# A change to a kernel

A Trainium2 kernel in raw Bass. Each change is traced through the code before it is run; then its result is given, and at the end why.

## The inputs

From the reference program:

~~~python
D_MODEL = 2048
BATCH = 1
SEQ = 256
DEPTH = 1
CTX_LEN = 256
GRID_W = 64
MIX_WIDTH = D_MODEL
MLSTM_HEAD_DIM = 128
MLSTM_HEADS = (MIX_WIDTH // 2) // MLSTM_HEAD_DIM
MLSTM_WIDTH = MLSTM_HEADS * MLSTM_HEAD_DIM
MLSTM_CHUNK = 128
DIFF_V_DIM = 128
DIFF_QK_DIM = DIFF_V_DIM // 2
DIFF_HEADS = (MIX_WIDTH - MLSTM_WIDTH) // DIFF_V_DIM
DIFF_WIDTH = DIFF_HEADS * DIFF_V_DIM
ROPE_FREQS = DIFF_QK_DIM // 4
ROPE_BASE = 10000.0
Q_BLOCK = 128
D_FF = 5632
CONV_W = 3
N_MOD = 6
EPS = 1e-6
OFF_MQ = 0
OFF_MK = MLSTM_WIDTH
OFF_MV = 2 * MLSTM_WIDTH
OFF_MO = 3 * MLSTM_WIDTH
OFF_MG = 4 * MLSTM_WIDTH
OFF_DQ = OFF_MG + 4 * MLSTM_HEADS
OFF_DK = OFF_DQ + DIFF_HEADS * 2 * DIFF_QK_DIM
OFF_DV = OFF_DK + DIFF_HEADS * 2 * DIFF_QK_DIM
IN_COLS = OFF_DV + DIFF_WIDTH
DEPTH_2 = 2
ROPE_THETA = 10000.0
GQA_HEADS = 8
GQA_KV_HEADS = 2
GQA_GROUP = GQA_HEADS // GQA_KV_HEADS
GQA_HEAD_DIM = 128
GQA_WIDTH = GQA_HEADS * GQA_HEAD_DIM
MLA_HEADS = 8
MLA_NOPE_DIM = 128
MLA_ROPE_DIM = 64
def setup_inputs(seed=0):
    out = dict(first_inputs(seed))
    for name, value in second_inputs(seed + 1).items():
        if name != "x":
            out[name + "_2"] = value
    return out
def setup_inputs(seed=0):
    import zlib
    import numpy as np
    out = dict(_drawn_inputs(seed))
    spreads = {}
    factors = {'g_pre_mix': 4.003,
     'g_post_mix': 3.4,
     'conv_qk_b': 8.0,
     'g_mlstm': 6.493,
     'lambda_q1': 8.0,
     'lambda_k1': 2.952,
     'lambda_q2': 2.944,
     'g_diff': 4.935,
     'g_pre_ffn': 2.818,
     'g_post_ffn': 3.78,
     'conv_ffn_b': 7.447,
     'ctx_2': 4.299,
     'b_ada_2': 8.0,
     'norm_g_2': 8.0,
     'q_gain_2': 8.0,
     'k_gain_2': 8.0,
     'cq_gain_2': 8.0,
     'ckv_gain_2': 8.0,
     'w_uq_2': 3.735,
     'final_g_2': 2.911}
    for name, (base, spread) in spreads.items():
        noise = np.random.default_rng([zlib.crc32(name.encode()), seed]).standard_normal(out[name].shape)
        drawn = base * np.exp(spread * noise) if base else spread * noise
        out[name] = __import__('jax').numpy.asarray(drawn.astype(out[name].dtype))
    for name, factor in factors.items():
        out[name] = (out[name] * factor).astype(out[name].dtype)
    return out
~~~

## The kernel

This version passes the check below. Parts that the changes do not touch are left out, as marked.

~~~python
import math
from contextlib import ExitStack
import numpy as np
import concourse.bass as bass
from concourse import mybir
F32 = mybir.dt.float32
F32R = mybir.dt.float32r
I32 = mybir.dt.int32
ACT = mybir.ActivationFunctionType
ALU = mybir.AluOpType
AX_X = mybir.AxisListType.X
P = 128
D = 2048
KT = D // P
LAT_TILES = (0, 1)
# ... lines 16 to 20 left out
D_FF = 5632
FF_TILES = D_FF // P
# ... lines 23 to 36 left out
TURN_AFTER = 2
LEAD = 4
LAM_INIT = 0.8 - 0.6 * math.exp(-0.0)
C_IDENT, C_TRIU, C_TRIL = 0, 128, 256
# ... lines 41 to 66 left out
        for at, n in ((C_GROPE, 32), (C_MROPE, 16)):
# ... lines 68 to 76 left out
    def __init__(self, kind, w, ktiles, col, width, tiles, lhs, act, dve, pe=None, pool=None, store=None):
        self.kind, self.w, self.ktiles, self.col, self.width = kind, w, ktiles, col, width
        self.tiles, self.lhs = tiles, lhs
        self.act, self.dve, self.pe, self.pool, self.store = act, dve, pe, pool, store
        self.n_units = ktiles if kind == "F" else (ktiles + UNIT_K - 1) // UNIT_K
# ... lines 82 to 84 left out
        self.both, self.fma, self.prefill = 0, None, None
# ... lines 86 to 89 left out
        self.bank = 0
        self.number = None
        self.leave_after = LEAVE_AFTER
        self.leave_units = None
        self.later = []
# ... lines 95 to 101 left out
def leave_step(steps, at, g):
    if g.leave_units is None:
        return min(at + g.leave_after, len(steps))
    mains = [i for i, (m, _) in enumerate(steps) if i > at and m.kind != "F"]
    return mains[g.leave_units] if g.leave_units < len(mains) else len(steps)
class Phase:
    def __init__(self, steps, side, first, then, hooks):
        self.steps = steps
        self.hooks = hooks
# ... lines 111 to 123 left out
        for at, (g, j) in enumerate(steps):
            if j == g.n_units - 1:
                turn = g.turn_at if g.kind == "F" else min(at + TURN_AFTER, end)
# ... lines 127 to 138 left out
def build(nc, A):
    ctx = ExitStack()
    with ctx:
        def sem(name):
            return ctx.enter_context(nc.semaphore(name))
        BASE = 16512
        KB = 1024
        S0 = BASE
        R0 = S0 + 14144
        H0 = R0 + 64 * KB
        W0 = H0 + 64 * KB
        SPARE = W0 + 64 * KB
        def place(name, shape, at, dt=F32):
            return nc.alloc_sbuf_tensor_at(name, shape, dt, offset=at)
        bank = ctx.enter_context(nc.psum_tensor("bank", [P, 8 * 512], F32))
        banks = [bank[:, 512 * i:512 * i + 512] for i in range(8)]
        at = [S0]
# ... lines 156 to 170 left out
        ident = cst[:, C_IDENT:C_IDENT + P]
# ... lines 172 to 185 left out
        evac_act = sem("evac_act")
        evac_dve = sem("evac_dve")
# ... lines 188 to 217 left out
        dve_order = sem("dve_order")
# ... lines 219 to 224 left out
        conv_in = sem("conv_in")
        conv_out = sem("conv_out")
# ... lines 227 to 274 left out
        def chain(eng, who, ins):
            counts[who] += 1
            ins.then_inc(order[who], 1)
            eng.wait_ge(order[who], counts[who])
# ... lines 279 to 314 left out
        def gemms(mains, sums=(), lead=8, tail=3, rest=4, side=None, first=None, then=None, start=(), hooks=None, hosts=None, prev=(), fill=0, ready=None, late=None, needs=None):
# ... lines 316 to 365 left out
        def aux_dmas(eng, pairs):
            for dst, src in pairs:
                eng.dma_start(dst, src).then_inc(aux_landed, 16)
# ... lines 369 to 384 left out
        def head_norms(dve, parts, stats, scratch, after=None):
# ... lines 386 to 455 left out
        later = [
# ... lines 457 to 468 left out
        V_QKW, V_QKB, V_CQ, V_CKV, V_FFW, V_FFB = 128, 176, (192, 196), (200, 204), 256, 256 + 3 * 88
# ... lines 470 to 472 left out
        def s0_pe(e):
            e.wait_ge(c_landed, 16 * len(c_rows))
            e.transpose(banks[0][:, 0:128], vrows[:, 0, :], ident).then_inc(t_pe, 1)
        def s0_act_loads(e):
            for dst, src in c_rows:
                e.dma_start(dst, src).then_inc(c_landed, 16)
        def s0_act(e):
# ... lines 480 to 483 left out
            e.activation(c_wide[:, :, 0:2], sc_t[:, 0:32].rearrange("p (v k) -> p k v", v=2), ACT.Copy).then_inc(t_act, 1)
# ... lines 485 to 489 left out
        def vec_pe(e):
            e.wait_ge(aux_landed, 16 * len(later))
            for copied in norm_copy:
                e.wait_ge(copied, KT // 2)
            for i, (b, n, _) in enumerate(VB[1:]):
                e.transpose(banks[4 + i][:, 0:n], vrows[0:n, b, :], ident[0:n, 0:n]).then_inc(t_pe, 1)
# ... lines 496 to 512 left out
        def step(who, n=1):
# ... lines 514 to 516 left out
        def mod_groups(w, b, pair, vecs):
            out = []
            for q in range(D // 512):
                for blk, vec in vecs:
# ... lines 521 to 527 left out
                    def act(e, g, i=i):
                        if i >= 2:
                            e.wait_ge(mod_out, i - 1)
                        e.activation(mrow[i % 2][0:32 * MOD_COLS, :], banks[g.bank][0:32 * MOD_COLS, :], ACT.Copy).then_inc(row_ready, 1)
# ... lines 532 to 540 left out
                    def dve(e, g, i=i, vec=vec, q=q):
                        e.wait_ge(mod_out, i + 1)
                        turned = banks[g.bank + 1][:, :].rearrange("p (k r) -> p k r", r=P)
# ... lines 544 to 554 left out
        def sum_groups(w, b, pair, blk, vec=None, both=0, row=None, gain=None):
            out = []
            for half in range(D // FMA_W):
# ... lines 558 to 564 left out
                turned = max(acc_used[a] for a in mine)
# ... lines 566 to 570 left out
                def pool(e, mine=mine, turned=turned, zeroed=zeroed, col=col, row0=row0, half=half):
                    if turned:
                        e.wait_ge(sum_out, turned)
# ... lines 574 to 598 left out
                def pe(e, g, mine=mine):
                    e.wait_ge(fma_done, g.fmas[-1])
                    e.wait_ge(evac_act, g.banks_from.number + 1)
                    e.wait_ge(evac_dve, g.banks_from.number + 1)
                    if g.number:
                        e.wait_ge(sum_evac, g.number)
# ... lines 605 to 618 left out
                def dve(e, g, mine=mine, half=half, row0=row0):
                    e.wait_ge(sum_out, g.number + 1)
# ... lines 621 to 636 left out
                def store(e, g, mine=mine, half=half):
                    e.wait_ge(sum_evac, g.number + 1)
# ... lines 639 to 647 left out
        def gate_load(dst, row, n, need):
            def pool(e):
                e.wait_ge(rows_stored, 16 * need)
                for i in range(n):
                    e.dma_start(dst[:, i, :], gate_rows[row + i:row + i + 1, :].broadcast_to([P, D])).then_inc(gate_landed, 16)
# ... lines 653 to 660 left out
        def norm_join(group0, X, nt, z, tmp, hi, lo, gain, v_shift, v_scale, pre, late, spin):
# ... lines 662 to 664 left out
            segs = [(0, 2 * P, 0)] + ([(2 * P, 4 * P, 1)] if nt == 4 else [])
# ... lines 666 to 668 left out
                def dve(e):
                    if q >= 2:
                        e.wait_ge(norm_tr, kb + 2 * q - 2)
                    for t in range(nt):
                        last = e.tensor_scalar(z[:, q % 2, t, :], X[:, t, 2 * P * q:2 * P * q + 2 * P], tiny[:, 56 + t:57 + t], None, ALU.mult)
                    last.then_inc(norm_rows, 1)
                return dve
            def first_dve(e):
# ... lines 677 to 680 left out
                e.wait_ge(sum_evac, late.number + 1)
# ... lines 682 to 684 left out
            def spin_pe(e):
                before = group0.banks_from
                e.wait_ge(evac_act, before.number + 1)
                e.wait_ge(evac_dve, before.number + 1)
# ... lines 689 to 730 left out
            def hooks(steps):
                def parts(at):
# ... lines 733 to 736 left out
                    for q in range(KT // 2):
                        yield "pe", at(group0, max(q - 1, 0)), turn_pe(q)
                        later = 0 if q < 2 else at(group0, 7) + 1 if q == 7 else at(group0, q + 1)
# ... lines 740 to 748 left out
        def turn_piece(X, tiles, k, hi, lo, scale):
# ... lines 750 to 756 left out
            def act(e, bank):
                e.wait_ge(lat_tr, n)
                e.activation(hi[:, k, 0:w], bank[:, 0:w], ACT.Copy, scale=vecT[:, scale + k:scale + k + 1]).then_inc(lat_hi, 1)
            def dve(e, bank):
                e.wait_ge(lat_hi, n)
                e.scalar_tensor_tensor(lo[:, k, 0:w], bank[:, 0:w], vecT[:, scale + k:scale + k + 1],
                                       hi[:, k, 0:w].bitcast(F32), ALU.mult, ALU.subtract).then_inc(lat_lo, 1)
            return pe, act, dve
        def rows_piece(X, hi, lo):
# ... lines 766 to 771 left out
            def act(e, bank):
                e.wait_ge(lat_tr, n)
                e.activation(hi[:, :], bank[:, :], ACT.Copy).then_inc(lat_hi, 1)
            def dve(e, bank):
                e.wait_ge(lat_hi, n)
                e.tensor_tensor(lo[:, :], bank[:, :], hi[:, :].bitcast(F32), ALU.subtract).then_inc(lat_lo, 1)
            return pe, act, dve
        def turn_join(group0, X, tiles, hi, lo, order, held=0, more=None):
# ... lines 780 to 796 left out
            def hi_act(q):
                def act(e):
                    for i in (2 * q, 2 * q + 1):
                        e.wait_ge(cat_tr, base + i + 1)
                        e.activation(hi[:, 2 * order[q] + i % 2, 0:w], banks[b0 + i % 4][:, 0:w], ACT.Copy).then_inc(cat_hi_done, 1)
                return act
            def lo_dve(q):
                def dve(e):
                    for i in (2 * q, 2 * q + 1):
                        k = 2 * order[q] + i % 2
                        e.wait_ge(cat_hi_done, base + i + 1)
                        e.tensor_tensor(lo[:, k, 0:w], banks[b0 + i % 4][:, 0:w], hi[:, k, 0:w].bitcast(F32),
                                        ALU.subtract).then_inc(cat_lo_done, 1)
                return dve
            def hooks(steps):
                def parts(at):
                    for q in range(KT // 2):
                        yield "pe", at(group0, max(q - 2, 0)), turn_pe(q)
                        later = at(group0, 7) + 1 if q == 7 else at(group0, q + 1)
# ... lines 816 to 822 left out
            def turned(e):
                e.wait_ge(cat_tr, base + KT)
            return hooks, ready, turned
        def act_copies(dst, func=ACT.Copy):
            def act(e, g):
                for j, t in enumerate(g.tiles):
                    if j % 2 == 0:
                        last = e.activation(dst(t), banks[g.bank + j][:, 0:g.width], func)
                last.then_inc(evac_act, 1)
            return act
        def dve_copies(dst):
            def dve(e, g):
                for j, t in enumerate(g.tiles):
                    if j % 2 == 1:
                        last = e.tensor_copy(dst(t), banks[g.bank + j][:, 0:g.width])
                last.then_inc(evac_dve, 1)
            return dve
        def proj(w, ktiles, col, width, tiles, lhs, dst):
            return Group("A", w, ktiles, col, width, tiles, lhs, act_copies(dst), dve_copies(dst))
        def proj_act(w, ktiles, col, width, tiles, lhs, dst):
            def act(e, g):
                for j, t in enumerate(g.tiles):
                    last = e.activation(dst(t), banks[g.bank + j][:, 0:g.width], ACT.Copy)
                last.then_inc(evac_act, 1)
            def dve(e, g):
                e.sem_inc(evac_dve, 1)
            return Group("A", w, ktiles, col, width, tiles, lhs, act, dve)
        a_items, a_heads, a_kheads = [0], [0], [0]
        def attention(nheads, qtiles, key_tiles, comps, scale, q_of, k_of, v_of, out_of, bufs, group=1, pool=None, extra={}, ahead=0, probs_free=None):
# ... lines 852 to 865 left out
            if C == 2:
                q_bank, k_bank, scores_banks, turned, products = banks[7], banks[1], ((2, 3), (4, 5)), (0, 0), (6, 6)
            else:
                q_bank, k_bank, scores_banks, turned, products = banks[0], banks[1], ((2,), (3,)), (4, 5), (6, 7)
# ... lines 870 to 928 left out
            def act_kcopy(e, h):
# ... lines 930 to 932 left out
                e.activation(kT[:, kidx(h) % 2, 0:keys], k_bank[:, 0:keys], ACT.Copy).then_inc(a_kcopy, 1)
# ... lines 934 to 947 left out
            def act_trcopy(e, i):
# ... lines 949 to 952 left out
                e.activation(PT[:, i % 2, 0:keys], banks[turned[i % 2]][:, 0:keys], ACT.Copy).then_inc(a_trcopy, 1)
# ... lines 954 to 1011 left out
        def queries_nope_rope(nq, qn, qr_of, q_hi, q_lo, qr, k_hi, k_lo, kr_hi, kr_lo):
# ... lines 1013 to 1021 left out
            def act(e, h):
                if h >= 2:
                    e.wait_ge(a_scores, ib + (h - 1) * nq)
                e.activation(q_hi[:, h % 2, 0:w], qn[:, h, 0:w], ACT.Copy)
                e.wait_ge(a_prep, hb + h + 1)
                e.activation(qr[:, h % 2, 0:w], q_bank[:, 0:w], ACT.Copy).then_inc(a_qhi, 1)
            def dve(e, h):
                e.wait_ge(a_qhi, sb + h + 1)
                low = qr[64:128, h % 2, 0:w]
                e.tensor_tensor(low, q_bank[64:128, 0:w], low.bitcast(F32), ALU.subtract)
                e.tensor_tensor(q_lo[:, h % 2, 0:w], qn[:, h, 0:w], q_hi[:, h % 2, 0:w].bitcast(F32),
                                ALU.subtract).then_inc(a_qcopy, 1)
# ... lines 1034 to 1040 left out
        def queries_grouped(nq, q_of, k_of, scale, q_hi, q_lo, k_hi, k_lo, k_free):
# ... lines 1042 to 1058 left out
            def act(e, h):
                e.wait_ge(a_prep, hb + h + 1)
                if h % 4 == 0:
                    e.activation(k_hi[:, h // 4, :], k_bank[:, :], ACT.Copy).then_inc(a_khi, 1)
                if h >= 2:
                    e.wait_ge(a_scores, ib + (h - 1) * nq)
                e.activation(q_hi[:, h % 2, 0:w], q_bank[:, 0:w], ACT.Copy, scale=scale).then_inc(a_qhi, 1)
            def dve(e, h):
                if h % 4 == 0:
                    e.wait_ge(a_khi, khb + h // 4 + 1)
                    e.tensor_tensor(k_lo[:, h // 4, :], k_bank[:, :], k_hi[:, h // 4, :].bitcast(F32), ALU.subtract).then_inc(a_kcopy, 1)
                e.wait_ge(a_qhi, sb + h + 1)
                e.scalar_tensor_tensor(q_lo[:, h % 2, 0:w], q_bank[:, 0:w], scale, q_hi[:, h % 2, 0:w].bitcast(F32),
                                       ALU.mult, ALU.subtract).then_inc(a_qcopy, 1)
# ... lines 1073 to 1077 left out
        def layer_attention(qtiles, keys_of, queries, v_of, out_of, bufs, gates, gate_col, gates_out, extra={}, ahead=0, probs_free=None):
# ... lines 1079 to 1087 left out
            score_banks, turned, products = (2, 3), (4, 5), (6, 7)
# ... lines 1089 to 1104 left out
            def pe_scores(e, i):
                h, n = items[i]
                _, c, keys = span_of(i)
# ... lines 1108 to 1152 left out
            def act_trcopy(e, i):
# ... lines 1154 to 1157 left out
                e.activation(PT[:, i % 2, 0:keys], banks[turned[i % 2]][:, 0:keys], ACT.Copy).then_inc(a_trcopy, 1)
# ... lines 1159 to 1220 left out
        hT_hi = place("b1_hT_hi", [P, KT, TOK], H0, F32R)
        hT_lo = place("b1_hT_lo", [P, KT, TOK], H0 + 32 * KB, F32R)
        junk1 = place("b1_junk", [P, D], W0 + 32 * KB)
        tmp1 = place("b1_tmp", [P, 4, TOK], W0 + 40 * KB)
        xT = place("b1_xT", [P, KT, TOK], H0 + 32 * KB)
# ... lines 1226 to 1229 left out
        def start_squares(e):
            for t in range(4):
                start_square(e, t)
            e.sem_inc(norm_sq, 1)
# ... lines 1234 to 1237 left out
            def dve(e):
                e.tensor_scalar(x1[:, t, :], x1[:, t, :], tiny[:, 56 + t:57 + t], None, ALU.mult).then_inc(norm_x, 1)
            return dve
        XB = 6
        def start_turn(k0, k1):
            def pe(e):
                e.wait_ge(norm_x, 4)
                for k in range(k0, k1):
                    if k >= XB:
                        e.wait_ge(norm_copy[k % 2], (k - XB) // 2 + 1)
                    for t in range(4):
                        mm = e.transpose(banks[2 + k % XB][:, P * t:P * t + P], x1[:, t, P * k:P * k + P], ident)
                    mm.then_inc(norm_tr, 1)
            return pe
        def start_copy_act(k):
            def act(e):
                e.wait_ge(norm_tr, k + 1)
                e.activation(xT[:, k, :], banks[2 + k % XB][:, :], ACT.Copy).then_inc(norm_copy[0], 1)
            return act
        def start_copy_dve(k):
            def dve(e):
                e.wait_ge(norm_tr, k + 1)
                e.tensor_copy(xT[:, k, :], banks[2 + k % XB][:, :]).then_inc(norm_copy[1], 1)
            return dve
        def start_scales(q):
            def dve(e):
                sc = modv[:, 1, QK * q:QK * q + QK, :]
                g = vecT[:, V_GMIX + QK * q:V_GMIX + QK * q + QK].unsqueeze(2).broadcast_to([P, QK, 2])
                e.wait_ge(mod_evac_dve, 2 * q + 2)
                e.scalar_tensor_tensor(sc, sc, 1.0, g, ALU.add, ALU.mult).then_inc(norm_mod, 1)
            return dve
        def start_affine(k):
            def act(e):
# ... lines 1271 to 1274 left out
                for c in range(2):
                    s = slice(256 * c, 256 * c + 256)
                    last = e.activation(tmp1[:, k % 4, s], xT[:, k, s], ACT.Identity,
# ... lines 1278 to 1308 left out
        for q in range(2):
            gs.append(proj(w_in, KT, OFF_DQ + 512 * q, 512, LAT_TILES, lhs1,
# ... lines 1311 to 1319 left out
        def drope_dve(e):
            e.wait_ge(evac_act, dk_group.number + 1)
            e.wait_ge(evac_dve, dk_group.number + 1)
            for src in (o1[:, :, 1024:2048], dk[:, :, :]):
                for t in LAT_TILES:
# ... lines 1325 to 1330 left out
                    for half in range(2):
                        for ax in range(2):
                            chain(e, "dve", e.tensor_tensor(
                                r5[:, :, ax, half, :], x5[:, :, ax, 1 - half, :],
                                s4[:, ax, half, :].unsqueeze(1).broadcast_to([P, 16, 16]), ALU.mult))
# ... lines 1336 to 1341 left out
        whole = lambda g: [(g, j) for j in range(g.n_units)]
# ... lines 1343 to 1354 left out
        hooks = {"pe": {}, "act": {}, "dve": {}, "pool": {}}
        def hook(hooks, who, at, what):
            hooks[who].setdefault(at, []).append(what)
# ... lines 1358 to 1361 left out
        for at, k0, k1 in ((9, 0, 6), (12, 6, 12), (15, 12, 16)):
# ... lines 1363 to 1388 left out
        at = len(start) + 8
        hook(hooks, "act", at, vec_act)
        hook(hooks, "dve", at, lam_dve)
        hook(hooks, "pool", len(start) + 1, mods_out)
        for n, m in enumerate(mods):
            m.bank = 0
            m.banks_from = mods[n - 1] if n else None
        dq0.bank, dk0.bank = 2, 4
        for m in mods:
            m.plain = set(range(m.n_units))
        dq1.banks_from, dk1.banks_from = mods[-1], dk0
        gemms([dq1, dk1] + gs[4:6], sums_mix + sums_ffn[0:1], hosts=[(8, 7), (15, 8), (23, 8)], side=(dk_group, drope_dve, 1), then=rows_out, start=start, hooks=hooks, needs=needs)
        bufs1 = (place("b1_qT", [P, 2, 256], W0 + 48 * KB), place("b1_kT", [P, 2, TOK], W0 + 50 * KB),
                 place("b1_P", [P, 2, 2, TOK], W0 + 54 * KB), place("b1_PT", [P, 2, TOK], W0 + 62 * KB))
        attention(HEADS, LAT_TILES, ALL_TILES, 2, 64.0 ** -0.5,
                  lambda h, t: o1[:, t, 1024 + HD * h:1024 + HD * h + HD], lambda h, t: dk[:, t, HD * h:HD * h + HD],
                  lambda h, t: dv[:, t, HD * h:HD * h + HD],
                  lambda h, t: o1[:, t, 1024 + HD * h:1024 + HD * h + HD], bufs1)
        mq = place("b1_mq", [P, 8, 256], W0 + 16 * KB)
        mk = place("b1_mk", [P, 8, TOK], W0 + 24 * KB)
        mv = place("b1_mv", [P, 4, HEADS, HD + 1], W0 + 40 * KB)
# ... lines 1410 to 1430 stand in the diff
                                                           ALU.mult, ALU.add))
                    e.scalar_tensor_tensor(d[:, :, 0:255], u[:, :, 1:256],
                                           vecT[:, w_at + 2 * ntile_feat + f:w_at + 2 * ntile_feat + f + 1],
                                           d[:, :, 0:255], ALU.mult, ALU.add).then_inc(conv_out, 1)
            return n, act_part, dve_part
        def conv_group_qk(col, feat0, dst, tiles, kscale):
            ntok = P * len(tiles)
            n, ap, dp = conv_evac(None, V_QKW, V_QKB, 16, feat0, dst, ntok)
            n_conv[1] += 1
            def act(e, g):
                ap(e, g)
                e.wait_ge(conv_in, 4 * n + 4)
                e.sem_inc(evac_act, 1)
            def rest(e):
                dp(e, g, (2, 3))
                e.wait_ge(conv_out, 4 * n + 4)
                e.sem_inc(evac_dve, 1)
            def silu(js):
                def act(e):
                    e.wait_ge(conv_out, 4 * n + js.stop)
                    last = e.activation(dst[:, js, :], dst[:, js, :], ACT.Silu)
                    if kscale:
                        chain(e, "act", last)
                        last = e.activation(dst[:, js, :], dst[:, js, :], ACT.Copy, scale=HD ** -0.5)
                    last.then_inc(silu_out, 1) if js.stop == 4 else None
                return act
            g = Group("B", w_in, KT, col, 512, tiles, lhs1, act, lambda e, g: dp(e, g, (0, 1)))
            g.later = [("dve", 1, rest), ("act", 1, silu(slice(0, 2))), ("act", 2, silu(slice(2, 4)))]
            return g
        def mq_groups():
            return [conv_group_qk(512 * q, 4 * q, mq[:, 4 * q:4 * q + 4, :], LAT_TILES, False) for q in range(2)]
# ... lines 1462 to 1464 left out
        def gT_act(e, g):
            e.activation(gT[:, :], banks[g.bank][0:32, :], ACT.Copy).then_inc(evac_act, 1)
        def gT_dve(e, g):
            e.sem_inc(evac_dve, 1)
        mg = Group("B", w_in, KT, OFF_MG, 32, ALL_TILES, lhs1, gT_act, gT_dve)
        def mv_copy(q):
            def act(e, g):
                for j in (0, 2):
                    last = e.activation(mv[:, j, 4 * q:4 * q + 4, 0:HD],
                                        banks[g.bank + j][:, :].rearrange("p (h d) -> p h d", d=HD), ACT.Copy)
                last.then_inc(evac_act, 1)
            def dve(e, g):
                for j in (1, 3):
                    last = e.tensor_copy(mv[:, j, 4 * q:4 * q + 4, 0:HD],
                                         banks[g.bank + j][:, :].rearrange("p (h d) -> p h d", d=HD))
                last.then_inc(evac_dve, 1)
            return Group("A", w_in, KT, 2048 + 512 * q, 512, ALL_TILES, lhs1, act, dve)
        def act_only(dst, func):
            def act(e, g):
                for j, t in enumerate(g.tiles):
                    last = e.activation(dst(t), banks[g.bank + j][:, 0:g.width], func)
                last.then_inc(evac_act, 1)
            def dve(e, g):
                e.wait_ge(unit_used, g.units[-1] + 1)
                e.sem_inc(evac_dve, 1)
            return act, dve
        def mo_group(q):
            a, d_ = act_only(lambda t, q=q: mo[:, t, 512 * q:512 * q + 512], ACT.Sigmoid)
            return Group("A", w_in, KT, 3072 + 512 * q, 512, LAT_TILES, lhs1, a, d_)
# ... lines 1494 to 1502 left out
            def act(e):
                for h in range(HEADS):
                    last = e.activation(o1[:, 0, HD * h:HD * h + HD], o1[:, t, 1024 + HD * h:1024 + HD * h + HD], ACT.Square,
                                        accum_out=tiny[:, 8 * t + h:8 * t + h + 1])
                last.then_inc(diff_sq, 1)
                e.wait_ge(diff_sq, t + 1)
# ... lines 1509 to 1514 left out
            def dve(e):
                e.wait_ge(aux_landed, n_aux_gd)
                for h in range(h0, h0 + 4):
                    x = o1[:, t, 1024 + HD * h:1024 + HD * h + HD]
                    last = e.scalar_tensor_tensor(x, x, tiny[:, 16 + 8 * t + h:17 + 8 * t + h], gdb[:, :], ALU.mult, ALU.mult)
                chain(e, "dve", last)
# ... lines 1521 to 1535 left out
        onehot = place("b1_onehot", [HEADS, HEADS, P], H0)
        M_rows = place("b1_M_rows", [HEADS, 2, 2, P], H0 + 18 * KB)
        CH = [(2, 3, 0, 1), (3, 2, 1, 0)]
        EDGE = [P - 1, 0]
        gmb = place("b1_gmb", [P, 1024], H0 + 52 * KB)
        sq = place("b1_sq", [P, HD], H0 + 57 * KB)
# ... lines 1542 to 1545 left out
        def gates_turn_pe(e):
            e.wait_ge(evac_act, mg.number + 1)
            for t in range(4):
                mm = e.transpose(banks[1][:, 32 * t:32 * t + 32], gT[:, P * t:P * t + P], ident[0:32, 0:32])
# ... lines 1550 to 1562 left out
        def gates_rows_pe(e):
            e.wait_ge(t_dve, g_dve + 2)
            for d in range(2):
                for t in range(4):
                    e.matmul(banks[d][0:HEADS, P * t:P * t + P], la[:, 2 * t + d, :], tri[d], start=True, stop=True)
                    mm = e.transpose(banks[2 + d][0:HEADS, P * t:P * t + P], iv[:, 2 * t + d, :], ident)
# ... lines 1569 to 1581 left out
            def dve(e):
                e.tensor_tensor(f[:, :, sh:P], a_[:, :, sh:P], a_[:, :, 0:P - sh], ALU.max)
                e.tensor_copy(f[:, :, 0:sh], a_[:, :, 0:sh])
                e.tensor_tensor(b[:, :, 0:P - sh], b_[:, :, 0:P - sh], b_[:, :, sh:P], ALU.max)
                chain(e, "dve", e.tensor_copy(b[:, :, P - sh:P], b_[:, :, P - sh:P]))
# ... lines 1587 to 1654 left out
        def later_hooks(hooks, steps):
            mains = [(at, g, j) for at, (g, j) in enumerate(steps) if g.kind != "F"]
            for at, g, j in mains:
                if j == g.n_units - 1:
                    leave = min(at + LEAVE_AFTER, len(steps))
                    units = [at_ for at_, _, _ in mains if at_ > leave]
                    for who, behind, what in g.later:
                        hook(hooks, who, units[behind - 1] if behind <= len(units) else len(steps), what)
# ... lines 1663 to 1756 left out
        def m_act(e):
# ... lines 1758 to 1770 left out
            def b(i):
# ... lines 1772 to 1775 left out
                e.activation(Cn[:, i % 2, :, :], banks[3][:, 0:258].rearrange("p (c t) -> p c t", c=2),
                             ACT.Copy).then_inc(m_act_b, 1)
            def c(i):
# ... lines 1779 to 1782 left out
                for j in range(2):
                    last = e.activation(ti[:, i % 2, j, :], banks[6][:, 129 * j:129 * j + 129], ACT.Copy,
# ... lines 1785 to 1792 left out
            e.activation(M_rows[:, :, :, :], Mrow[:, :, :, :], ACT.Copy).then_inc(t_act, 1)
# ... lines 1794 to 1862 left out
        cat_hi = place("b1_cat_hi", [P, KT, 256], H0, F32R)
        cat_lo = place("b1_cat_lo", [P, KT, 256], H0 + 16 * KB, F32R)
# ... lines 1865 to 1874 left out
        def residual_load(X, x_src, gate, row, stored):
            need = aux_total(1)
            def pool(e):
                aux_dmas(e, [(X[:, 0:2, :], x_src.rearrange("(t p) d -> p t d", p=P))])
                gate_load(gate, row, 1, stored)(e)
            return pool, need
        def gated_group(w, ktiles, i, lhs, u, gate, gates):
            n = n_seen["swap"] = n_seen.get("swap", 0) + 1
            def act(e, g):
# ... lines 1884 to 1890 left out
                last.then_inc(evac_act, 1)
            def dve(e, g):
                if i == 0:
                    e.wait_ge(gate_landed, 16 * gates)
                c = slice(512 * i, 512 * i + 512)
                e.tensor_tensor(u[:, 0, c], banks[g.bank][:, :], gate[:, 0, c], ALU.mult).then_inc(first_gated, 1)
                e.wait_ge(second_squared, n)
                e.tensor_tensor(u[:, 1, c], banks[g.bank + 1][:, :], gate[:, 0, c], ALU.mult).then_inc(evac_dve, 1)
            return Group("A", w, ktiles, 512 * i, 512, LAT_TILES, lhs, act, dve)
        def residual(last_group, u, X, out, junk, need, ctx_done=None):
# ... lines 1901 to 1906 left out
            def act(e):
                for n, (t, h) in enumerate(halves):
                    e.wait_ge(norm_res, rb + n + 1)
                    chain(e, "act", e.activation(junk[:, :], out[:, t, 1024 * h:1024 * h + 1024], ACT.Square,
                                                 accum_out=tiny[:, 8 + n:9 + n]))
                e.sem_inc(norm_sq, 1)
            def dve(e):
                e.wait_ge(evac_act, last_group.number + 1)
# ... lines 1915 to 1932 left out
        y1 = place("b1_y", [P, 2, D], H0 + 32 * KB)
        X1 = place("b1_X", [P, 2, D], H0 + 48 * KB)
# ... lines 1935 to 1937 left out
        for g in gs_out:
            g.order = diff_first
        def mix(at):
            yield "dve", at(gs_out[0], 2), mix_pre
            yield "pool", at(gs_out[0], 7) + 1, turned0
            yield "pool", at(gs_out[0], 7) + 1, res1
        join0, ready0, turned0 = turn_join(gs_out[0], o1, LAT_TILES, cat_hi, cat_lo, diff_first, held=4, more=mix)
        res1, need1 = residual_load(X1, x_dram, gate1, 0, rows_mix)
        sums_ffn[3].late = True
        gemms(gs_out, sums_ffn[3:4], hosts=[(9, 18)], hooks=join0, ready=ready0)
        f_hi = place("f_hT_hi", [P, KT, 256], H0, F32R)
        f_lo = place("f_hT_lo", [P, KT, 256], H0 + 16 * KB, F32R)
        junk3 = place("f_junk", [P, 1024], W0 + 16 * KB)
        tmp3 = place("f_tmp", [P, 4, 256], W0 + 8 * KB)
        z3 = place("f_z", [P, 2, 2, 2 * P], W0 + 20 * KB)
        pre1 = residual(gs_out[3], y1, X1, X1, junk3, need1)
        a_hi = place("f_a_hi", [P, FF_TILES, 256], H0 + 32 * KB, F32R)
        a_lo = place("f_a_lo", [P, FF_TILES, 256], H0 + 76 * KB, F32R)
        fg = place("f_gate", [P, 4, 256], H0 + 120 * KB)
# ... lines 1957 to 1990 stand in the diff
                e.tensor_tensor(fv_[:, :, :], fv_[:, :, :], fg[:, :, :], ALU.mult).then_inc(ffn_mult, 1)
            def cast2(e):
                e.wait_ge(ffn_mult, j + 1)
                e.activation(a_hi[:, 4 * j:4 * j + 4, :], fv_[:, :, :], ACT.Copy).then_inc(ffn_cast, 1)
            def low2(e):
# ... lines 1996 to 2005 stand in the diff
            gs += ff_groups(j)
# ... lines 2007 to 2013 stand in the diff
        def ready_prods(e, k):
            e.wait_ge(prods, k // 4 + 1)
        y2 = place("f_y", [P, 2, D], H0)
        X2 = place("f_X", [P, 2, D], H0 + 16 * KB)
        gate2 = place("f_gatebc", [P, 1, D], W0 + 56 * KB)
        X3 = place("l0_X", [P, 4, D], W0)
        load2, need2 = residual_load(X2, x_spill, gate2, 1, rows_ffn)
        def res2(e):
            e.wait_ge(prods, FF_TILES // 4)
            e.wait_ge(unit_used, gs_up[-1].units[-1] + 1)
            load2(e)
        gs_down = [gated_group(A["w_down"][0], FF_TILES, q, (a_hi, a_lo), y2, gate2, 2) for q in range(4)]
        ctx_free = 11
        def ctx_load(e):
            e.wait_ge(unit_used, gs_down[3].units[ctx_free - 1] + 1)
            e.dma_start(X3[:, 2:4, :], A["ctx_2"][0].rearrange("(t p) d -> p t d", p=P)).then_inc(ctx2_landed, 16)
        def ctx_squares(t):
            def act(e):
                e.wait_ge(ctx2_landed, 16)
                b = gs_down[3].bank
                for i in range(4):
                    chain(e, "act", e.activation(banks[b + 2 + i % 2][:, :], X3[:, 2 + t, 512 * i:512 * i + 512], ACT.Square,
                                                 accum_out=tiny[:, 12 + 4 * t + i:13 + 4 * t + i]))
                e.sem_inc(ctx_sq, 1)
# ... lines 2038 to 2052 left out
        def layer(l, RA, RB, X, pre_norm, prev, late):
            last = l == 1
            tag = f"l{l}"
            qt = LAT_TILES if last else ALL_TILES
# ... lines 2057 to 2077 left out
            def squares(e, g, stat, parts):
                n = len(g.tiles)
                for j in list(range(0, n, 2)) + list(range(1, n, 2)):
                    if j == 1:
                        e.wait_ge(evac_dve, g.number + 1)
# ... lines 2083 to 2085 left out
                last.then_inc(evac_act, 1)
            def normed(ktiles, col, width, tiles, dst, stat, parts):
                def act(e, g):
                    for j, t in enumerate(g.tiles):
                        if j % 2 == 0:
                            last = e.activation(dst(t), banks[g.bank + j][:, 0:g.width], ACT.Copy)
                    chain(e, "act", last)
                    squares(e, g, stat, parts)
                return Group("A", w, ktiles, col, width, tiles, lhs, act, dve_copies(dst))
            def kv_act(e, g):
                for j in (0, 2):
                    e.activation(k[:, j, :], banks[g.bank + j][:, 0:256], ACT.Copy)
                    last = e.activation(v[:, j, :], banks[g.bank + j][:, 256:512], ACT.Copy)
                chain(e, "act", last)
                squares(e, g, lambda t, h: ms_h[:, 8 * nq + 2 * t + h:8 * nq + 2 * t + h + 1], [(0, HD), (HD, 2 * HD)])
            def kv_dve(e, g):
# ... lines 2102 to 2104 left out
                x_.then_inc(evac_dve, 1)
            heads4 = [(HD * h, HD * h + HD) for h in range(4)]
            gs = [Group("A", w, KT, 1024, 512, ALL_TILES, lhs, kv_act, kv_dve)]
# ... lines 2108 to 2114 left out
            for i, (c, dcol) in enumerate(((1536, 0), (2048, 512), (3648, 1024), (4160, 1536))):
                n = n_gst[0]
                n_gst[0] += 1
                def g_act(e, g, i=i, n=n):
# ... lines 2119 to 2122 left out
                    x_.then_inc(evac_act, 1)
                def g_dve(e, g):
                    e.wait_ge(unit_used, g.units[-1] + 1)
                    e.sem_inc(evac_dve, 1)
                def g_pool(e, g, n=n, dcol=dcol):
                    e.wait_ge(evac_act, g.number + 1)
                    e.dma_start(g_spill[0:P * nq, dcol:dcol + 512].rearrange("(t p) d -> p t d", p=P),
                                gst[n % 2][:, :, :]).then_inc(g_stored[n % 2], 16)
                gs.append(Group("A", w, KT, c, 512, qt, lhs, g_act, g_dve, store=g_pool))
# ... lines 2132 to 2150 left out
            def heads_rsqrt(e):
                e.wait_ge(evac_act, q_group.number + 1)
# ... lines 2153 to 2157 left out
                def dve(e):
                    for x, y in heads:
                        last = e.scalar_tensor_tensor(x, x, y, gain, ALU.mult, ALU.mult)
                    chain(e, "dve", last)
# ... lines 2162 to 2165 left out
            def kr_rope(e):
                e.wait_ge(evac_act, kr_group.number + 1)
                for t in LAT_TILES:
# ... lines 2169 to 2171 left out
            def lat_rsqrt(e):
                e.wait_ge(evac_act, kr_group.number + 1)
                chain(e, "dve", e.tensor_tensor(ms_l[:, nq:nl], ms_l[:, nq:nl], ckv_rest, ALU.add))
                rsqrt_start(e, ms_l, y_l, t_l, 1.0 / 512)
            def lat_rsqrt_rest(e):
                rsqrt_steps(e, ms_l, y_l, t_l, 2)
                e.sem_inc(lat_rs, 1)
            def lat_scale(i0, i1):
                def act(e):
                    e.wait_ge(lat_rs, rs_now)
                    e.wait_ge(evac_dve, kr_group.number + 1)
                    for i in range(i0, i1):
                        x_ = cq[:, i, :] if i < nq else ckv[:, i - nq, :]
                        e.activation(x_, x_, ACT.Copy, scale=y_l[:, i:i + 1]).then_inc(lat_scaled, 1)
# ... lines 2186 to 2188 left out
            def in_hooks(steps):
# ... lines 2190 to 2198 left out
                for t in LAT_TILES:
                    work += heads_rope(kh[t], t) + heads_rope(qh[t], t)
                for n, what in enumerate(work):
                    hook(hooks, "dve", main_units(steps, 3 + (2 * n if last else n), q_group), what)
# ... lines 2203 to 2242 left out
            def q_nope(h0):
                def act(e, g):
                    for j in range(4):
                        last = e.activation(qn[:, h0 + j, :], banks[g.bank + j][:, 0:P * nq], ACT.Copy, scale=mla_scale)
                    last.then_inc(evac_act, 1)
                def dve(e, g):
                    e.sem_inc(evac_dve, 1)
# ... lines 2250 to 2252 left out
            def q_rope():
                def act(e, g):
# ... lines 2255 to 2260 left out
                    last.then_inc(evac_act, 1)
                def dve(e, g):
                    e.sem_inc(evac_dve, 1)
# ... lines 2264 to 2266 left out
            def k_nope(h0):
                kn = n_seen["k_nope"] = n_seen.get("k_nope", 0) + 4
                def act(e, g):
                    for j in range(4):
                        last = e.activation(k_hi[:, h0 + j, :], banks[g.bank + j][:, :], ACT.Copy)
                        last.then_inc(k_hi_done, 1)
                    e.wait_ge(k_hi_done, kn)
                    e.sem_inc(evac_act, 1)
                def dve(e, g):
                    for j in range(4):
                        e.wait_ge(k_hi_done, kn - 3 + j)
                        last = e.tensor_tensor(k_lo[:, h0 + j, :], banks[g.bank + j][:, :], k_hi[:, h0 + j, :].bitcast(F32),
                                               ALU.subtract)
                    last.then_inc(evac_dve, 1)
# ... lines 2281 to 2291 left out
            def qr_ready(e):
                e.wait_ge(evac_act, uq_group.number + 1)
# ... lines 2294 to 2320 left out
            gate = place(tag + "_gate", [P, 1 if last else 2, D], RA + 32 * KB)
# ... lines 2322 to 2339 left out
            def res_act(i):
                def act(e, g):
                    for j, t in enumerate(g.tiles):
                        e.wait_ge(res_out, n_res + nq * i + j + 1)
                        chain(e, "act", e.activation(rj[:, :], Xr[:, t, 512 * i:512 * i + 512], ACT.Square,
                                                     accum_out=tiny[:, 4 * t + i:4 * t + i + 1]))
                    e.sem_inc(evac_act, 1)
                return act
            def res_dve(i):
                def dve(e, g):
# ... lines 2350 to 2359 left out
                    e.sem_inc(evac_dve, 1)
                return dve
            def final(i):
                def dve(e):
                    c = slice(512 * i, 512 * i + 512)
                    for t in LAT_TILES:
                        x_ = e.tensor_tensor(zf[:, t, c], Xr[:, t, c], fg_[:, c], ALU.mult)
                    chain(e, "dve", x_)
# ... lines 2368 to 2372 left out
            join, ready_cat, turned = turn_join(gs[0], o, qt, c_hi, c_lo, list(range(8)), more=loads_at)
            def sums_in(e):
                e.wait_ge(evac_act, out_group.number + 1)
# ... lines 2376 to 2391 left out
            def fin_act(e):
                e.wait_ge(fin_out, 1)
                for h in range(2):
                    c = slice(1024 * h, 1024 * h + 1024)
                    e.activation(zf[:, 1, c], zf[:, 1, c], ACT.Copy, scale=tiny[:, 61:62]).then_inc(fin_act_out, 1)
# ... lines 2397 to 2415 left out
        def split_and_leave(e, who, phase, split, leave, side=None):
# ... lines 2417 to 2434 left out
        def barrier(e, who, n, wait=True):
            if who == "pool":
                e.sem_inc(stage_done, 1)
# ... lines 2438 to 2441 left out
        def walk(e, who, do_gemms, split=None):
            n_bar = 0
            pending = False
            for at, (kind, how, what) in enumerate(program):
# ... lines 2446 to 2448 left out
                else:
                    if pending:
                        n_bar += 1
                        barrier(e, who, n_bar)
# ... lines 2453 to 2467 left out
                    barrier(e, who, n_bar, wait=who != "pe" or ready is None)
        block = ctx.enter_context(nc.Block())
        @block.sync
        def _(sp):
# ... lines 2472 to 2504 left out
        def act_split(e, g, j):
# ... lines 2506 to 2511 left out
            e.activation(slot(w_hi[u % SPLIT_SLOTS], g.width), slot(raw[s % RAW_SLOTS], g.width),
                         ACT.Copy).then_inc(hi_ready, 1)
        def used(e, g):
            if g.kind == "M":
                e.wait_ge(plain_used, g.plains[g.n_units - 1])
# ... lines 2517 to 2524 left out
        def _(act):
# ... lines 2526 to 2543 left out
        def _(dve):
            walk(dve, "dve", lambda e, ph: split_and_leave(e, "dve", ph, dve_split, dve_leave, ph.side), dve_split)
        @block.gpsimd
        def _(pool):
# ... lines 2548 to 2605 left out
        def _(pe):
            def run(e, phase, g, j):
                if (g, j) in phase.needs:
                    phase.needs[g, j](e)
                if j == 0 and g.sums_from is not None:
                    e.wait_ge(sum_evac, g.sums_from.number + 1)
                if j == 0 and g.banks_from is not None:
                    before = g.banks_from
                    if before.kind == "M":
                        e.wait_ge(row_ready, before.number + 1)
                        if g.kind != "M":
                            e.wait_ge(mod_evac_dve, before.number + 1)
                    else:
                        e.wait_ge(evac_act, before.number + 1)
                        e.wait_ge(evac_dve, before.number + 1)
# ... lines 2621 to 2666 left out
~~~

## The check

Each version is built for the chip and then run in the instruction-level simulator with its race detector on. The run must end, and the outputs must be finite and agree with the reference within bounds. A version can fail by a data race, a semaphore race, a deadlock, NaN or inf, wrong values, a read of memory that it has not written, or a refusal by the build. The simulator fills memory that was never written with NaN and refuses most reads of bytes that still belong to an earlier tile. The race detector takes semaphore waits and drains, with what follows from them, as order. Queue order serves between TensorE's matmuls and transposes, except in the row-tile case below; on another engine it does not order a compute instruction's write after an earlier compute instruction's read, whatever the distance. It also counts as data races, when nothing orders them, two engines on one PSUM bank and 32-partition quadrant, reads included; two matmuls from different row tiles of one tiling mode into one bank and quadrant; and two Pool instructions in which different Q7 cores both read or both write the same 16 partitions, the cores being counted from each operand's start partition. A wait on an engine's compute instruction covers its earlier compute instructions. Most reads of SBUF or PSUM bytes last written under another tensor's name are refused, padding included.

## Change 1, to the kernel above

~~~diff
--- before.py
+++ after.py
@@ -1410,21 +1410,21 @@
         mo = place("b1_mo", [P, 2, 1024], W0 + 57472)
         gt = place("b1_gt", [P, 4, 32], SPARE + 1536)
         n_conv = [0, 0]
-        def conv_evac(g, w_at, b_at, ntile_feat, feat0, dst, ntok):
+        def conv_evac(g, w_at, b_at, ntile_feat, feat0, dst, ntok, source=lambda g, j: banks[g.bank + j][:, :]):
             n = n_conv[0]
             n_conv[0] += 1
             segs = ntok // 256
             def act_part(e, g):
                 for j in range(4):
                     f = feat0 + j
-                    e.activation(dst[:, j, :], banks[g.bank + j][:, 0:ntok], ACT.Identity,
+                    e.activation(dst[:, j, :], source(g, j)[:, 0:ntok], ACT.Identity,
                                  bias=vecT[:, b_at + f:b_at + f + 1],
                                  scale=vecT[:, w_at + ntile_feat + f:w_at + ntile_feat + f + 1]).then_inc(conv_in, 1)
             def dve_part(e, g, js=range(4)):
                 for j in js:
                     f = feat0 + j
                     e.wait_ge(conv_in, 4 * n + j + 1)
-                    u = banks[g.bank + j][:, 0:ntok].rearrange("p (s t) -> p s t", s=segs)
+                    u = source(g, j)[:, 0:ntok].rearrange("p (s t) -> p s t", s=segs)
                     d = dst[:, j, :].rearrange("p (s t) -> p s t", s=segs)
                     chain(e, "dve", e.scalar_tensor_tensor(d[:, :, 1:256], u[:, :, 0:255],
                                                            vecT[:, w_at + f:w_at + f + 1], d[:, :, 1:256],
@@ -1957,34 +1957,56 @@
         fv_ = place("f_val", [P, 4, 256], H0 + 124 * KB)
         w_up = A["w_up"][0]
         prods = sem("ffn_prods")
+        tokens = [place(f"f_tokens{i}", [P, FF_TILES // 4, 2, 512], H0 + (32 + 44 * i) * KB) for i in range(2)]
+        up_turned = sem("up_turned")
+        up_groups = [0]
+        def turned_features(g, j):
+            return banks[g.bank + 2 + j // 2][:, 256 * (j % 2):256 * (j % 2) + 256]
+        def up_group(j, half, conv):
+            n = up_groups[0]
+            up_groups[0] += 1
+            out = tokens[half][:, j, :, :]
+            def act(e, g):
+                e.activation(out[:, 0, :], banks[g.bank][:, :], ACT.Copy).then_inc(evac_act, 1)
+            def dve(e, g):
+                e.tensor_copy(out[:, 1, :], banks[g.bank + 1][:, :]).then_inc(evac_dve, 1)
+            g = Group("A", w_up, KT, D_FF * half + 512 * j, 512, LAT_TILES, (f_hi, f_lo), act, dve)
+            def turn(e):
+                e.wait_ge(evac_act, g.number + 1)
+                e.wait_ge(evac_dve, g.number + 1)
+                if n >= 2:
+                    e.wait_ge(conv_out, 4 * (conv - 2) + 4)
+                for f in range(4):
+                    for t in range(2):
+                        mm = e.transpose(turned_features(g, f)[:, P * t:P * t + P], out[:, t, P * f:P * f + P], ident)
+                mm.then_inc(up_turned, 1)
+            def turned(e):
+                e.wait_ge(up_turned, n + 1)
+            return g, turn, turned
         def ff_groups(j):
-            n1, ap1, dp1 = conv_evac(None, V_FFW, V_FFB, 88, 4 * j, fg, 256)
+            n1, ap1, dp1 = conv_evac(None, V_FFW, V_FFB, 88, 4 * j, fg, 256, turned_features)
+            gate, gate_turn, gate_turned = up_group(j, 0, n1)
             s = n_conv[1]
             n_conv[1] += 1
-            def act1(e, g):
+            def act1(e):
                 if j > 0:
                     e.wait_ge(prods, j)
-                ap1(e, g)
-                e.wait_ge(conv_in, 4 * n1 + 4)
-                e.sem_inc(evac_act, 1)
-            def conv1(e):
-                dp1(e, gate, (2, 3))
-                e.wait_ge(conv_out, 4 * n1 + 4)
-                e.sem_inc(evac_dve, 1)
+                gate_turned(e)
+                ap1(e, gate)
+            def conv1(js):
+                return lambda e: dp1(e, gate, js)
             def silu1(e):
                 e.wait_ge(conv_out, 4 * n1 + 4)
                 e.activation(fg[:, :, :], fg[:, :, :], ACT.Silu).then_inc(silu_out, 1)
-            n2, ap2, dp2 = conv_evac(None, V_FFW, V_FFB, 88, FF_TILES + 4 * j, fv_, 256)
-            def act2(e, g):
+            n2, ap2, dp2 = conv_evac(None, V_FFW, V_FFB, 88, FF_TILES + 4 * j, fv_, 256, turned_features)
+            val, val_turn, val_turned = up_group(j, 1, n2)
+            def act2(e):
                 if j > 0:
                     e.wait_ge(prods, j)
-                ap2(e, g)
-                e.wait_ge(conv_in, 4 * n2 + 4)
-                e.sem_inc(evac_act, 1)
-            def conv2(e):
-                dp2(e, val, (2, 3))
-                e.wait_ge(conv_out, 4 * n2 + 4)
-                e.sem_inc(evac_dve, 1)
+                val_turned(e)
+                ap2(e, val)
+            def conv2(js):
+                return lambda e: dp2(e, val, js)
             def mult2(e):
                 e.wait_ge(conv_out, 4 * n2 + 4)
                 e.wait_ge(silu_out, s + 1)
@@ -1996,10 +2018,9 @@
                 e.wait_ge(ffn_cast, j + 1)
                 e.tensor_tensor(a_lo[:, 4 * j:4 * j + 4, :], fv_[:, :, :], a_hi[:, 4 * j:4 * j + 4, :].bitcast(F32),
                                 ALU.subtract).then_inc(prods, 1)
-            gate = Group("B", w_up, KT, 512 * j, 512, LAT_TILES, (f_hi, f_lo), act1, lambda e, g: dp1(e, g, (0, 1)))
-            val = Group("B", w_up, KT, D_FF + 512 * j, 512, LAT_TILES, (f_hi, f_lo), act2, lambda e, g: dp2(e, g, (0, 1)))
-            gate.later = [("dve", 1, conv1), ("act", 2, silu1)]
-            val.later = [("dve", 1, conv2), ("dve", 3, mult2), ("act", 5, cast2), ("dve", 5, low2)]
+            gate.later = [("pe", 2, gate_turn), ("act", 6, act1), ("dve", 6, conv1((0, 1))), ("dve", 7, conv1((2, 3))), ("act", 8, silu1)]
+            val.later = [("pe", 2, val_turn), ("act", 6, act2), ("dve", 6, conv2((0, 1))), ("dve", 7, conv2((2, 3))),
+                         ("dve", 9, mult2), ("act", 11, cast2), ("dve", 11, low2)]
             return [gate, val]
         gs = []
         for j in range(FF_TILES // 4):
@@ -2007,7 +2028,12 @@
         join1, ready1 = norm_join(gs[0], X1, 2, z3, tmp3, f_hi, f_lo, V_GFFN, 3, 4, pre1, sums_ffn[3], 8)
         def up_hooks(steps):
             hooks = join1(steps)
-            later_hooks(hooks, steps)
+            mains = [(at, g, j) for at, (g, j) in enumerate(steps) if g.kind != "F"]
+            for i, (_, g, j) in enumerate(mains):
+                if j == g.n_units - 1:
+                    for who, behind, what in g.later:
+                        at = mains[i + 1 + behind][0] if i + 1 + behind < len(mains) else len(steps)
+                        hook(hooks, who, at, what)
             return hooks
         gemms(gs, sums_post + sums_l0[0], lead=12, hooks=up_hooks, ready=ready1, prev=gs_out[2:4], fill=3, late=sums_ffn[3])
         gs_up = gs
~~~

### Trace

1. The hunks in order.
   - `conv_evac` gains `source`, default `banks[g.bank + j][:, :]`; both the ACT read and the DVE read now go through it.
   - New `tokens[0]`, `tokens[1]`, each `[P, 11, 2, 512]` fp32, at H0+32 KB and H0+76 KB; new semaphore `up_turned`; new `turned_features`, in banks `g.bank + 2` and `g.bank + 3`.
   - New `up_group`: kind A, tokens evacuated by ACT (tile 0) and DVE (tile 1), then eight transposes on TensorE.
   - `ff_groups`: `act1`, `act2`, `conv1`, `conv2` become later hooks; they no longer raise `evac_act` or `evac_dve`.
   - The two B groups go, and the `later` lists get new distances, with a "pe" entry.
   - `up_hooks` places hooks at `mains[i + 1 + behind]`.

2. Space and aliasing. Each token tensor takes 11·2·512·4 = 45056 B = 44 KB. `tokens[0]` covers H0+32..76 KB and `tokens[1]` H0+76..120 KB, ending where `fg` starts. They lie exactly on `a_hi` and `a_lo`: slice j of `tokens[0]` is 4 KB at H0+(32+4j) KB, and `a_hi[:, 4j:4j+4, :]` is the same 4 KB. Can `cast2(j)` overwrite tokens still being transposed? It waits `ffn_mult >= j+1`; `mult2` waits `conv_out >= 4*n2+4`; those convolutions wait `conv_in`, raised by ACT after `val_turned`, which waits for the last val transpose. The gate transposes precede it on TensorE. The Trainium skill's "TensorE: Matmul & The Clock Gate" states that matmuls complete in program order. `low2` follows `ffn_cast`. Both overwrites are ordered.

3. Names and first reads. The transposes read `out[:, t, ...]`, written under the token name: t=0 by ACT, t=1 by DVE. `turn` waits for both evacuation counts. `a_hi` and `a_lo` are written under their own names before the down projection reads them. Older tensors under the token bytes include `y1` (H0+32..48 KB) and `X1` (H0+48..64 KB). The y1 values feed the normalised input of group 0, so token slice 0 is written after their use. Token slices 4 to 7 meet X1 at j=4 to 7; the order of the X1 spill is in left-out lines. No missing order can be shown from those bytes.

4. Shapes and values. For f=0, t=0 the input is `[128,128]` of tokens and the output columns 0..127 of bank+2; t=1 gives 128..255. f=1 uses columns 256..511 of the same bank; f=2 and f=3 use bank+3. The result is feature by token, as `conv_evac` expects, with 256 columns. Input, identity and PSUM output are all fp32. ACT and DVE copies out of PSUM are legal. Transpose operands and access patterns are consistent.

5. Hook distances. The join uses eight units per 16-tile group. Let the last unit of val(j-1) be at main index i. Then:

   | Hook | Main index |
   |---|---|
   | `act2(j-1)` | i+7 |
   | `conv2` | i+7 and i+8 |
   | `mult2` | i+10 |
   | `cast2` and `low2` | i+12 |
   | gate(j) last unit | i+8 |
   | its turn | i+11 |
   | `act1(j)` | i+15 |

   `act1(j)` waits `prods >= j`, raised at i+12, so each engine's own later hook does not hold up the needed one. At j=0 that wait is absent; at j=5 and j=10 the distances are the same. At the end all are clamped to `len(steps)`, in append order: TensorE turn, ACT part, DVE parts, then multiply, cast and low part. No cycle appears. `LEAVE_AFTER` and the split slot count are left out, so the wait of `turn` on evacuation cannot be bounded completely.

6. Reuse of the turned banks. For n>=2, `turn` waits `conv_out >= 4*(conv-2)+4`. Conv numbers are allotted gate, val, gate, val, so conv-2 is the group two back. For relative group 2 this asks for four increments of relative conv 0. The fourth DVE convolution waited for `conv_in` of the fourth ACT read, so both readers are covered. The main matmuls write only bank+0 and bank+1, whose evacuations guard reuse. The banks used by F groups stand in left-out lines, so a clash with bank+2 or bank+3 is not established there.

7. Readers inside one turned bank. In the old B group, feature j had bank `g.bank + j`. Now features 0 and 1 share bank+2, and 2 and 3 share bank+3, on all 128 partitions. Does the per-feature handshake still separate ACT from DVE? ACT runs
   `e.activation(dst[:, j, :], source(g, j)[:, 0:ntok], ...).then_inc(conv_in, 1)` for j=0,1,2,3 with nothing between them. DVE runs `e.wait_ge(conv_in, 4 * n + j + 1)`.
   With relative n=0: ACT finishes feature 0 and `conv_in` becomes 1. DVE passes its wait for 1 and reads bank+2 columns 0..255. ACT's feature 1 read takes bank+2 columns 256..511. DVE waits for count 2 only before its own feature 1, after the feature 0 convolution. Nothing makes ACT hold feature 1 until `conv_out` or `dve_order` moves.

8. Could another wait close that pair? Before `ap1`, ACT waits `prods` and `up_turned`, both earlier events. `gate_turned` orders ACT after TensorE, not against DVE's first convolution. Both hooks sit at distance 6. A DVE split at the same main step may wait for that step's `hi_ready`, but that covers `act1` only if ACT puts its hook before the split while DVE puts its own after. Both engines go through the common `split_and_leave`, whose body is left out; no printed asymmetry supplies such an order. DVE's second hook is at distance 7, so feature 2 may be covered by the next split, but feature 0 is already exposed. For the last val group both DVE hooks are at `len(steps)`, with no further split between them; there feature 2 can also meet ACT feature 3 in bank+3.

9. Does reading disjoint columns excuse it? The Trainium skill's "PSUM — Partial Sum Buffer" says that ScalarE and VectorE on one bank and quadrant collide even when both read and their columns are disjoint. All four quadrants overlap here. The check counts this as a data race.

10. Weighing. The token aliasing, names, transposed layout and bank reuse close. Some F-group banks and split constants are not printed, but their faults would only be possible. The definite finding is ACT feature 1 against DVE feature 0 in bank+2, recurring in all 22 up groups from the first `conv1` on. The forecast is a PSUM bank data race, before values matter.

Verdict before the run: it fails with a data race (chance of passing: 5 in 100).

### Result

The version failed with a data race.

~~~text
PsumBankConflict: PSUM bank conflict (core 0): DVE READ(bank) and the earlier Activation READ(bank) both use PSUM bank 6, partitions 0-31, and nothing orders them: the earlier instruction is Activation instruction #577 and engine DVE is only synchronized with Activation instructions through #576.
Prior Instruction I-3693 : ACT Activation out=[dt.float32@f_gate_139_set+256:[[1024, 128], [1, 256]]] in=[dt.float32@bank_set+3328:[[4096, 128], [1, 256]], dt.float32@vecT_50_set+521:[[608, 128], [1, 1]], dt.float32@vecT_50_set+345:[[608, 128], [1, 1]], 0] func=ActivationFunctionType.Identity  update:S[conv_in]++1
Current Instruction I-8787 : DVE TensorScalarPtr wait:S[conv_in]>=17 out=[dt.float32@f_gate_139_set+1:[[1024, 128], [1, 255]]] in=[dt.float32@bank_set+3072:[[4096, 128], [1, 255]], dt.float32@vecT_50_set+256:[[608, 128], [1, 1]], dt.float32@f_gate_139_set+1:[[1024, 128], [1, 255]]] op0=AluOpType.mult reverse0=False op1=AluOpType.add reverse1=False apply_transpose=False is_tensor_scalar_addr=False is_scalar_tensor_tensor=True is_tensor_tensor_scan=False negate_second_output=False  update:S[dve_order]++1
~~~

## Trying a fix

Step 7 found this. The wait `conv_in>=17` is 4·4+1: the first gate group, feature 0, bank 6 columns 0–255. Activation #577 is feature 1, columns 256–511. A repair must make DVE wait for both ACT reads of its bank.

~~~diff
--- before.py
+++ after.py
@@ -1424,5 +1424,5 @@
                 for j in js:
                     f = feat0 + j
-                    e.wait_ge(conv_in, 4 * n + j + 1)
+                    e.wait_ge(conv_in, 4 * n + (j | 1) + 1)
                     u = source(g, j)[:, 0:ntok].rearrange("p (s t) -> p s t", s=segs)
                     d = dst[:, j, :].rearrange("p (s t) -> p s t", s=segs)
~~~

DVE features 0 and 1 now wait for two ACT reads, features 2 and 3 for four, so ACT has left a turned bank before DVE enters it. `act_part` issues all four reads without waiting for DVE, so no cycle arises, in `conv_group_qk` either. The risk left is a hidden clash: the `F` groups' banks are not printed and may meet bank+2 or bank+3, which `evac_act` and `evac_dve` no longer protect. Chance of passing: 72 in 100.

The patched version passed the check.

The run confirms the order for this kernel; the patched version was not run on a chip. The patch cures the fault and keeps the turned layout. In `conv_group_qk`, where each feature has its own bank, it adds order not needed: DVE's feature 0 there also waits for ACT's feature 1, and feature 2 for feature 3. "A repair must make DVE wait" is too strong: the two reads only have to be ordered, so ACT could wait on `conv_out` instead, with the hooks placed so that the waits form no cycle. The forecast's `F`-group clash was a guess at left-out lines; the run raised none.

## Why change 1 failed

The rule that decides it stands in the check: two engines on one PSUM bank and quadrant race unless ordered, reads included. Before the change `banks[g.bank + j]` gave each feature a bank of its own, so a `conv_in` count of one feature also meant that ACT had left that bank.

A chip would be harmed too when the reads overlap in time: the Trainium skill's page "PSUM — Partial Sum Buffer" reports an error, and mostly wrong results for the colliding readers, when ScalarE and VectorE read one bank and quadrant, disjoint columns included (not run for this kernel).

The trace in hindsight. Step 7 decided it, and step 9 supplied the rule on reads in disjoint columns.

One remark in step 1 is loose: `conv1` and `conv2` already stood in the `later` lists before the change, for features 2 and 3; newly moved there are `act1`, `act2` and the DVE parts for features 0 and 1. The recounts hold: 45056 B per token tensor, hook indices i+7 to i+15, 22 up groups. That the race recurs in all 22, as step 10 has it, was not shown, since the run stopped at the first.

The doubt in step 8, whether the left-out `split_and_leave` orders the pair, is settled for the reported occurrence: it did not. Its guess that the next split may cover feature 2 stays open, and its last-group pair of features 2 and 3 was not seen in a run; the patched version orders both by `conv_in`. Steps 3, 5 and 6 rested partly on left-out lines about the spill, constants and F-group banks; the patched version keeps those placements and raised no fault there.

To carry over. When a change packs several per-feature PSUM sources into one bank and quadrant, recheck every handshake that counts features: an engine already at the next feature races with another engine still at the previous one unless a wait orders the two accesses, even when both only read and their columns are disjoint.
